# A change to a kernel

A Trainium2 kernel in raw Bass. Each change is traced through the code before it is run; then its result is given, and at the end why.

## The inputs

From the reference program:

~~~python
D_MODEL = 2048
BATCH = 1
SEQ = 512
DEPTH = 2
DEC_BATCH = 8
DEC_SEQ = 8
PAST_LEN = 2048
PAGE_SIZE = 128
A_HEADS = 16
A_KV_HEADS = 2
A_GROUP = A_HEADS // A_KV_HEADS
A_HEAD_DIM = 64
A_WIDTH = A_HEADS * A_HEAD_DIM
A_KV_WIDTH = A_KV_HEADS * A_HEAD_DIM
WINDOW = 128
CHUNK = 128
B_GROUPS = 4
B_WIDTH = D_MODEL - A_WIDTH
B_GROUP_DIM = B_WIDTH // B_GROUPS
EVEN_IN = 2 * A_WIDTH + 2 * A_KV_WIDTH + 3 * B_WIDTH
EVEN_OUT = A_WIDTH + B_WIDTH
R_HEADS = 8
R_KEY_DIM = D_MODEL // R_HEADS
R_VAL_DIM = 2 * R_KEY_DIM
R_K_WIDTH = R_HEADS * R_KEY_DIM
R_V_WIDTH = R_HEADS * R_VAL_DIM
R_CHUNK = 128
RET_IN = 2 * R_K_WIDTH + 2 * R_V_WIDTH
MEM_LEN = 256
X_HEADS = 4
X_HEAD_DIM = 128
X_WIDTH = X_HEADS * X_HEAD_DIM
N_ATTN_LAYERS = (DEPTH + 1) // 2
N_RET_LAYERS = DEPTH // 2
EPS = 1e-6
NEG_INF = -1e30
F32 = jnp.float32
kernel_name = 'hybrid_swa_gmlp_retention_step'
_drawn_inputs = setup_inputs
def setup_inputs(seed: int = 0) -> dict:
    key = jax.random.key(seed)
    ks = iter(jax.random.split(key, 32))
    def nrm(shape, scale):
        return scale * jax.random.normal(next(ks), shape, F32)
    na, nr = N_ATTN_LAYERS, N_RET_LAYERS
    return {
        'x_prompt': nrm((BATCH, SEQ, D_MODEL), 1.0),
        'x_sample': nrm((DEC_BATCH, DEC_SEQ, D_MODEL), 1.0),
        'cache_win_k': nrm((na, DEC_BATCH, WINDOW, A_KV_HEADS, A_HEAD_DIM), 1.0),
        'cache_win_v': nrm((na, DEC_BATCH, WINDOW, A_KV_HEADS, A_HEAD_DIM), 1.0),
        'state_ret': nrm((nr, DEC_BATCH, R_HEADS, R_KEY_DIM, R_VAL_DIM), 0.3),
        'cache_mem_k': nrm((DEPTH, DEC_BATCH, MEM_LEN, X_HEADS, X_HEAD_DIM), 1.0),
        'cache_mem_v': nrm((DEPTH, DEC_BATCH, MEM_LEN, X_HEADS, X_HEAD_DIM), 1.0),
        'mem_prompt': nrm((BATCH, MEM_LEN, D_MODEL), 1.0),
        'norm_mix': 1.0 + nrm((DEPTH, D_MODEL), 0.02),
        'w_in_even': nrm((na, D_MODEL, EVEN_IN), D_MODEL ** -0.5),
        'attn_sinks': nrm((na, A_HEADS), 1.0),
        'w_spatial': nrm((na, B_GROUPS, CHUNK, CHUNK), CHUNK ** -0.5),
        'b_spatial': 1.0 + nrm((na, B_GROUPS, CHUNK), 0.1),
        'norm_v_g': 1.0 + nrm((na, B_WIDTH), 0.02),
        'norm_v_b': nrm((na, B_WIDTH), 0.02),
        'w_out_even': nrm((na, EVEN_OUT, D_MODEL), EVEN_OUT ** -0.5),
        'w_in_ret': nrm((nr, D_MODEL, RET_IN), D_MODEL ** -0.5),
        'w_out_ret': nrm((nr, R_V_WIDTH, D_MODEL), R_V_WIDTH ** -0.5),
        'norm_cross': 1.0 + nrm((DEPTH, D_MODEL), 0.02),
        'norm_mem': 1.0 + nrm((DEPTH, D_MODEL), 0.02),
        'w_xq': nrm((DEPTH, D_MODEL, X_WIDTH), D_MODEL ** -0.5),
        'w_xk': nrm((DEPTH, D_MODEL, X_WIDTH), D_MODEL ** -0.5),
        'w_xv': nrm((DEPTH, D_MODEL, X_WIDTH), D_MODEL ** -0.5),
        'w_xo': nrm((DEPTH, X_WIDTH, D_MODEL), X_WIDTH ** -0.5),
        'norm_final': 1.0 + nrm((D_MODEL,), 0.02),
    }
def setup_inputs(seed=0):
    import zlib
    import numpy as np
    out = dict(_drawn_inputs(seed))
    spreads = {}
    factors = {'norm_v_g': 2.741,
     'norm_v_b': 2.874,
     'norm_cross': 8.0,
     'norm_mem': 2.803,
     'norm_final': 2.838}
    for name, (base, spread) in spreads.items():
        noise = np.random.default_rng([zlib.crc32(name.encode()), seed]).standard_normal(out[name].shape)
        drawn = base * np.exp(spread * noise) if base else spread * noise
        out[name] = __import__('jax').numpy.asarray(drawn.astype(out[name].dtype))
    for name, factor in factors.items():
        out[name] = (out[name] * factor).astype(out[name].dtype)
    return out
~~~

## The kernel

This version passes the check below. Parts that the changes do not touch are left out, as marked.

~~~python
from contextlib import ExitStack
import numpy as np
import concourse.bass as bass
from concourse import mybir
F32 = mybir.dt.float32
F32R = mybir.dt.float32r
ALU = mybir.AluOpType
ACT = mybir.ActivationFunctionType
AXX = mybir.AxisListType.X
P = 128
D = 2048
KT = D // P
SEQ = 512
DEC_B, DEC_T = 8, 8
NS = DEC_B * DEC_T
NT = SEQ // P
AH, AD, AG = 16, 64, 8
AW = AH * AD
WIN = 128
BW = D - AW
BG = 4
EVEN_IN = 2 * AW + 2 * 128 + 3 * BW
RH, RK, RV = 8, 256, 512
XH, XD, MEM = 4, 128, 256
XW = XH * XD
EPS = 1e-6
CW = 512
GK = 2
GPC = KT // GK
RING = 4
PT = NT + 1
# ... lines 32 to 82 left out
class Lin:
    def __init__(self, c, k=0, i=0):
        self.c, self.k, self.i = c, k, i
    def at(self, d=0):
        return self.c + d + (self.k * self.i if self.k else 0)
    def quarter(self, d=0):
        return (self.c + d) // RING + ((self.k // RING) * self.i if self.k else 0)
class BankPlan:
    def __init__(self):
        self.uses, self.fulls, self.where = [0] * 8, [0] * 8, {}
    def add(self, stage, names, trips=1):
# ... lines 94 to 104 left out
def acc_uses(tag, tiles):
    return [((tag, t), t, t != tiles[-1]) for t in tiles]
ALL = list(range(NT + 1))
E_POINTS = [(2, "qT"), (6, "Kb"), (10, "Ss"), (17, "pTs"), (25, "PVs")] + \
# ... lines 109 to 114 stand in the diff
    [(5 + 9 * c, f"U{c}0") for c in range(NT)] + [(7 + 9 * c, f"U{c}1") for c in range(NT)] + \
    [(p, f"W{b}0") for b, p in enumerate((3, 8, 12, 17, 21, 26, 30, 35))] + \
    [(p + 1, f"W{b}1") for b, p in enumerate((3, 8, 12, 17, 21, 26, 30, 35))]
RC_DRAINS = [(p + 3 if n[0] == "O" else p, n) for p, n in RC_POINTS]
RA_POINTS = [(4, "M00"), (8, "M01"), (12, "M02"), (18, "M10"), (22, "M11"), (26, "M12")]
RZ_POINTS = [(2 + 3 * n, name) for n, (_, name) in enumerate(RA_POINTS)]
# ... lines 121 to 124 left out
def make_plan():
    plan = BankPlan()
    plan.groups = {}
    plan.xt, plan.st = {}, {}
    state = Bag()
    state.g, state.xt, state.st, state.hi = 0, 0, 0, 0
    def weights(stage, chunks):
        plan.groups[stage] = state.g
        state.g += GPC * chunks
    def xt(stage, batches):
        plan.xt[stage] = state.xt
# ... lines 136 to 139 left out
    plan.hi = {}
    def highs(stage, n):
        plan.hi[stage] = state.hi
        state.hi += n
    def sqrt(stage, n):
        plan.st[stage] = state.st
        state.st += n
# ... lines 147 to 149 left out
    for c in range(4):
        plan.add("mem", acc_uses(c, [2 * (c // 2), 2 * (c // 2) + 1]))
    sqrt("n0", 1)
    xt("n0", 18)
    weights("even", 11)
    plan.add("kvq", [(n, b, s) for c in range(3) for n, b, s in acc_uses(c, ALL)])
# ... lines 156 to 163 stand in the diff
    weights("eout", 4)
    plan.add("eout", acc_uses("acc", ALL), trips=4)
    for layer in range(2):
        s = f"x{layer}"
        sqrt(s, 1)
# ... lines 169 to 198 left out
    plan.total = state.g
    return plan
PLAN = make_plan()
def build(nc, I, O, consts, rdec_d, zmask_d, x_scratch, mix_scratch):
    plan = PLAN
    with ExitStack() as ctx:
# ... lines 205 to 215 left out
        stat = sb("stat", [P, 96])
        bn = sb("bn", [P, 12])
# ... lines 218 to 222 left out
        def C(name, rows=P):
            o, w = COFF[name]
            return cst[0:rows, o:o + w]
# ... lines 226 to 239 left out
        X = R2[:, 0:5 * D].rearrange("p (t n) -> p t n", n=D)
        Z = R1[:, 0:5 * D].rearrange("p (t n) -> p t n", n=D)
        xg = Z
        c = Carve(R2, 5 * D)
        gbc, _, diag = c.take(D), c.take(512), c.take(NT + 1, P)
# ... lines 245 to 248 left out
        KV, SG = c.take(5, 256), c.take(5, AW)
        qst, qT, kT = c.take(NT, P), c.take(SEQ), c.take(SEQ + NS)
        S = c.take(2, 260)
        pT, qTs, oTs = c.take(4, P), c.take(DEC_B, 64), c.take(AG, NS)
        qs, kTs, Kraw, Vraw = c.take(64), c.take(WIN + NS), c.take(P), c.take(P)
        Ss, pTs = c.take(196), c.take(2 * P)
        wsT, wsTs = c.take(BG, P), c.take(BG, NS)
        bs, bss, sinkb, sinkr = c.take(BG), c.take(BG), c.take(AH), c.take(1)
# ... lines 257 to 263 stand in the diff
        Px, cpT, Ox, Sb = c.take(XH, MEM), c.take(8, P), c.take(XW), c.take(CW)
        c = Carve(R2, 5 * D)
        KVb = c.take(3, 2, XW)
        Vb = [qc[:, 0:2], qc[:, 2:4], Vm, KVb[:, 0], KVb[:, 1], KVb[:, 2],
# ... lines 268 to 284 left out
        squares_done, var_ready, std_ready = sem("squares_done"), sem("var_ready"), sem("std_ready")
        xn_ready, xt_hi_ready, stat_zero = sem("xn_ready"), sem("xt_hi_ready"), sem("stat_zero")
# ... lines 287 to 292 left out
        kb_in, vn_ready, small_in, ln_in = sem("kb_in"), sem("vn_ready"), sem("small_in"), sem("ln_in")
        ws_zeroed, ws_ready, sg_ready = sem("ws_zeroed"), sem("ws_ready"), sem("sg_ready")
# ... lines 295 to 298 left out
        v_in = [sem(f"values_in{b}") for b in range(DEC_B)]
# ... lines 300 to 305 left out
        def is_free(stage, name, i=0):
            b, n, _ = use(stage, name, i)
            return free[b], n + 1
        def is_full(stage, name, i=0):
            b, _, m = use(stage, name, i)
            return full[b], m + 1
        def is_drained(stage, name, i=0):
            b, n, _ = use(stage, name, i)
            return free[b], n + 2
        def was_full(stage, name, i=0):
# ... lines 316 to 328 left out
        def rows(t):
            return P if t < NT else NS
        block = ctx.enter_context(nc.Block())
        @block.sync
        def _(sp):
            def group(L, g, w, k0, col, width=CW):
                if not (L.k == 0 and L.c + g < RING):
                    sp.wait_ge(lo_ready, L.at(g - RING + 1))
                src = w.rearrange("(k p) n -> p k n", p=P)[:, k0:k0 + GK, bass.ds(col, width)]
                sp.dma_start(raw[:, g % RING, :, 0:width], src).then_inc(raw_loaded[g % RING], 16)
            def chunk(L, w, col, width=CW, k0=0):
                for g in range(GPC):
                    group(L, g, w, k0 + GK * g, col, width)
# ... lines 342 to 362 left out
            def chunk_a(L, h):
                for g in range(GPC):
                    sp.wait_ge(lo_ready, L.at(g - RING + 1))
                    for n, loaded in enumerate((raw_loaded, keys_loaded)):
                        src = wr.rearrange("(k p) n -> p k n", p=P)[:, GK * g:GK * g + GK, bass.ds(n * RH * RK + RK * h, RK)]
# ... lines 368 to 380 left out
            for t in ALL:
# ... lines 382 to 385 left out
                dst = O.y_prompt[0, t * P:(t + 1) * P, :] if t < NT else O.y_sample.rearrange("b t d -> (b t) d")
# ... lines 387 to 398 left out
        def _(pe):
# ... lines 400 to 430 left out
            def xt_tile(stage, t, at, src):
                per, m = (4, P) if t < NT else (8, NS)
                for q in range(KT // per):
                    pe.wait_ge(*is_free(stage, ("xt", at + q)))
                    bk = bank_of(stage, ("xt", at + q))
                    for k in range(per):
                        mm = tp(bk[:, k * m:(k + 1) * m], src[0:m, (q * per + k) * P:(q * per + k + 1) * P], m)
                    mm.then_inc(FULL(stage, ("xt", at + q)), 1)
# ... lines 439 to 447 left out
            def norm(stage, first_xn):
                for t in ALL:
                    pe.wait_ge(xn_ready, first_xn + t + 1)
                    norm_tile(stage, 4 * t, xg[:, t], diag[:, t], rows(t))
# ... lines 452 to 484 left out
            pe.wait_ge(ws_ready, 1)
# ... lines 486 to 490 left out
            def window_step(stage, j, i, name):
                pe.wait_ge(*is_free(stage, name, i))
                bk = bank_of(stage, name)
                kind = name.rstrip("0123")
# ... lines 495 to 507 left out
                elif kind == "QK":
                    ks = 0 if b else P
                    for kv in range(2):
                        if kv:
                            pe.drain()
# ... lines 513 to 538 left out
            def window_steps(stage, j, i, step):
                for point, name in E_POINTS:
                    if point == step:
                        window_step(stage, j, i, name)
            for pair in range(4):
                stage = f"pair{pair}"
# ... lines 545 to 551 stand in the diff
                            pe.wait_ge(*is_free("mixv", (t, q)))
                            bk = bank_of("mixv", (t, q))
                            for g in (2 * q, 2 * q + 1):
                                lhs = wsT[:, g] if t < NT else wsTs[0:NS, g]
                                mm = pe.matmul(bk[0:rows(t), (g % 2) * 256:(g % 2) * 256 + 256], lhs,
                                               Z[0:rows(t), t, AW + 256 * g:AW + 256 * g + 256], start=True, stop=True)
# ... lines 558 to 768 left out
            L = base + GPC + 3 * GPC * h
# ... lines 770 to 776 left out
            for half in range(2):
                L = plan.groups["rout"] + 4 * GPC * half
# ... lines 779 to 783 left out
        def _(act):
# ... lines 785 to 795 left out
            def chunk(L, groups=GPC, g0=0, between=None, evac=None):
                for g in range(groups):
                    if between:
                        between(range(PT * g, PT * (g + 1)))
                    if evac and g == groups - 1:
                        evac()
                    hi(L, g0 + g + RING)
            def copy(dst, src, **kw):
                return act.activation(dst, src, ACT.Copy, **kw)
            def xt_hi(stage, n, t, q):
                act.wait_ge(*is_full(stage, ("xt", n)))
                bk = bank_of(stage, ("xt", n))
                if t < NT:
                    dst = xh[:, 4 * q:4 * q + 4, t * P:(t + 1) * P]
                    src = bk[:, :].rearrange("p (k n) -> p k n", n=P)
                else:
                    dst = xs[:, 8 * q:8 * q + 8, 0:NS]
                    src = bk[:, :].rearrange("p (k n) -> p k n", n=NS)
# ... lines 814 to 820 left out
            def squares(src, tiles, junk):
                for t in tiles:
                    r = rows(t)
                    act.drain()
                    act.activation(junk[0:r, :], src[0:r, t], ACT.Square, accum_out=sq[0:r, t, 0:1]).then_inc(squares_done, 1)
            def chunk_squares(stage, tag, i, n):
                for t in ALL:
# ... lines 828 to 831 left out
                    act.drain()
            def sqrt(n, cols):
                act.wait_ge(var_ready, n + 1)
                act.activation(stat[:, 16:16 + cols], stat[:, 8:8 + cols], ACT.Sqrt).then_inc(std_ready, 1)
            def load_gain(g, xn_before):
                if xn_before:
                    act.wait_ge(xn_ready, xn_before)
                act.dma_start(gbc, g.partition_broadcast(P)).then_inc(g_in, 16)
            def load_x(scratch):
                for t in range(NT):
                    src = x_scratch[t * P:(t + 1) * P, :] if scratch else I.x_prompt[0, t * P:(t + 1) * P, :]
                    act.dma_start(X[:, t], src).then_inc(x_in, 16)
                src = x_scratch[SEQ:SEQ + NS, :] if scratch else I.x_sample.rearrange("b t d -> (b t) d")
                act.dma_start(X[0:NS, NT], src).then_inc(x_in, 16)
            act.dma_start(cst[:, :], consts).then_inc(consts_in, 16)
            for m in range(2):
                act.dma_start(memX[:, m], I.mem_prompt[0, m * P:(m + 1) * P, :]).then_inc(mem_in, 16)
# ... lines 849 to 867 left out
            def mem_evac(ch):
                l = ch // 2
                if ch >= 2:
                    act.wait_ge(mem_stored[ch % 2], 32)
                for m in range(2):
                    t = 2 * l + m
                    if m == 0:
                        act.wait_ge(*is_full("mem", (ch, t)))
                        bk = bank_of("mem", (ch, t))
                    else:
                        act.wait_ge(w_used, plan.groups["mem"] + GPC * (ch + 1))
                        bk = bank[t]
                    copy(memKV[:, ch % 2, m], bk[:, :]).then_inc(FREE("mem", (ch, t)), 1)
                act.drain()
                out = (O.mem_k_prompt, O.mem_v_prompt)[ch % 2]
                for m in range(2):
                    act.dma_start(out[l, 0, m * P:(m + 1) * P].rearrange("m h d -> m (h d)"), memKV[:, ch % 2, m]).then_inc(mem_stored[ch % 2], 16)
            for ch in range(4):
                chunk(Lin(plan.groups["mem"] + GPC * ch), evac=lambda: mem_evac(ch))
            sqrt(plan.st["n0"], 5)
# ... lines 888 to 905 stand in the diff
                    act.wait_ge(*is_full("kvq", (ch, t)))
                    bk = bank_of("kvq", (ch, t))
                    if ch == 0:
                        ins = copy(KV[:, t], bk[:, 0:256])
                    else:
# ... lines 911 to 917 stand in the diff
            act.wait_ge(*is_full("epre", "kTs"))
            bk = bank_of("epre", "kTs")
            copy(kTs[:, WIN:WIN + NS], bk[:, 0:NS]).then_inc(FREE("epre", "kTs"), 1)
            act.wait_ge(*is_full("epre", "qTs"))
            bk = bank_of("epre", "qTs")
            copy(qTs.rearrange("p b (g t) -> p g b t", t=DEC_T), bk[:, :].rearrange("p (g b t) -> p g b t", g=AG, t=DEC_T))\
# ... lines 924 to 928 left out
            act.drain()
            for out, cache, o in ((O.win_k_sample, I.cache_win_k, 0), (O.win_v_sample, I.cache_win_v, P)):
                act.dma_start(out[0, :, 0:WIN - DEC_T].rearrange("b w k d -> b (w k d)"),
                              cache[0, :, DEC_T:WIN].rearrange("b w k d -> b (w k d)")).then_inc(outs_done, 16)
                for b in range(DEC_B):
                    act.dma_start(out[0, b, WIN - DEC_T:WIN].rearrange("w k d -> w (k d)"), KV[b * DEC_T:(b + 1) * DEC_T, NT, o:o + P])\
# ... lines 935 to 942 stand in the diff
                if kind == "QK":
                    act.drain()
                    act.wait_ge(neg_ready, 4 * j + (b + 1))
                    ks = 0 if b else P
                    for kv in range(2):
                        ins = act.activation(S[:, kv, ks:257], S[:, kv, ks:257], ACT.Exp, bias=stat[:, 24 + kv:25 + kv],
                                             accum_out=stat[:, 26 + kv:27 + kv])
                    ins.then_inc(p_ready, 1)
# ... lines 951 to 954 left out
                elif kind != "PV":
                    act.wait_ge(*is_full(stage, name, i))
                    bk = bank_of(stage, name)
                    if kind == "qT":
                        ins = copy(qT, bk[:, :])
                    elif kind == "Kb":
                        ins = copy(kTs[:, 0:P], bk[:, 0:P])
                    elif kind == "pT":
                        src = bk[:, :].rearrange("p (a n) -> p a n", n=P)
                        ins = copy(pT, src) if b else copy(pT[:, 1:4:2], src[:, 1:4:2])
                    elif kind == "pTs":
                        copy(pTs[:, 0:P], bk[:, 0:P])
                        ins = copy(pTs[0:NS, P:2 * P], bk[0:NS, P:2 * P])
                    else:
                        ins = copy(oTs.rearrange("p g (b t) -> p g b t", t=DEC_T)[:, :, j], bk[:, 0:NS].rearrange("p (g t) -> p g t", t=DEC_T))
                    ins.then_inc(FREE(stage, name), 1)
            def window_steps(stage, j, i, steps):
# ... lines 972 to 977 stand in the diff
                    bk = bank_of(stage, (tag, t))
                    if t >= 2:
                        act.wait_ge(gated, 5 * n + (t - 1))
# ... lines 981 to 986 stand in the diff
                if pair == 2:
                    return
# ... lines 989 to 994 stand in the diff
                        ins = act.activation(SG[:, t, bass.ds(CW * i, CW)], bk[:, :], ACT.Silu)
                    ins.then_inc(FREE(stage, ("acc", t)), 1)
                if pair == 1:
                    act.wait_ge(*is_drained(stage, ("acc", NT), i))
                    g = SG[0:NS, NT, bass.ds(CW * i, CW)]
                    act.activation(g, g, ACT.Silu).then_inc(sg_ready, 1)
            for pair in range(4):
                stage = f"pair{pair}"
                with act.Fori(0, 2) as i:
                    j = 2 * pair + i
                    for dst, src in ((Kraw, I.cache_win_k), (Vraw, I.cache_win_v)):
                        act.dma_start(dst, src[0].rearrange("b w k d -> b w (k d)")[j]).then_inc(kb_in, 16)
                    chunk(Lin(base + GPC * (3 + 2 * pair), GPC, i),
# ... lines 1008 to 1014 stand in the diff
                        r = rows(t)
                        for q in range(2):
                            act.wait_ge(*is_full("mixv", (t, q)))
                        if t == NT:
                            act.wait_ge(vn_out, 16)
                        for g in range(BG):
                            bias = bs[:, g:g + 1] if t < NT else bss[0:r, g:g + 1]
                            ins = act.activation(Z[0:r, t, AW + 256 * g:AW + 256 * g + 256],
                                                 bank_of("mixv", (t, g // 2))[0:r, (g % 2) * 256:(g % 2) * 256 + 256], ACT.Identity, bias=bias)
                            if g % 2:
                                ins.then_inc(FREE("mixv", (t, g // 2)), 1)
# ... lines 1026 to 1032 left out
            def cross(l):
# ... lines 1034 to 1037 left out
                act.wait_ge(xn_ready, 9 + 10 * l + 1)
                act.dma_start(KVb[:, 0], O.mem_k_prompt[l, 0].rearrange("(m p) h d -> p m (h d)", p=P)).then_inc(cross_in, 16)
                def load_k(b):
                    s = (b + 1) % 3
                    act.dma_start(KVb[:, s], I.cache_mem_k[l, b].rearrange("(m p) h d -> p m (h d)", p=P)).then_inc(k_in[s], 16)
                def load_v(b):
                    act.dma_start(Vb[b], I.cache_mem_v[l, b].rearrange("(m p) h d -> p m (h d)", p=P)).then_inc(v_in[b], 16)
# ... lines 1045 to 1066 left out
                for t in range(NT):
# ... lines 1068 to 1070 left out
                    for h in range(XH):
                        bk = bank[2 * (t % 2) + h // 2]
                        ins = act.activation(Px[:, h], bk[:, (h % 2) * MEM:(h % 2 + 1) * MEM], ACT.Exp, scale=XD ** -0.5,
                                             bias=stat[:, 56 + 4 * (t % 2) + h:57 + 4 * (t % 2) + h],
                                             accum_out=stat[:, 48 + 4 * (t % 2) + h:49 + 4 * (t % 2) + h])
                        if h % 2:
                            ins.then_inc(FREE(st, f"S{t}{h // 2}"), 1)
# ... lines 1078 to 1100 left out
                for half in range(2):
                    ins = act.activation(Px[:, half], bk[:, half * MEM:(half + 1) * MEM], ACT.Exp, scale=XD ** -0.5,
# ... lines 1103 to 1136 left out
            def load_state(h, b):
                src = I.state_ret[0].rearrange("b h (k p) e -> b h p k e", p=P)[b, h]
# ... lines 1139 to 1170 left out
            def mixed_step(stage, h, i, name):
# ... lines 1172 to 1178 left out
                else:
                    dst, src = mt[:, :, SEQ:SEQ + NS], bk[:, 0:2 * NS].rearrange("p (k n) -> p k n", k=2)
# ... lines 1181 to 1184 left out
            def load_mix(half, g):
                k = slice(GK * g, GK * g + GK)
                src = mix_scratch[KT * half + GK * g:KT * half + GK * g + GK].rearrange("k p n -> p k n")
# ... lines 1188 to 1214 left out
            L = Lin(base + 2 * GPC + 3 * GPC * h)
# ... lines 1216 to 1249 left out
            for t in (1, 3):
                copy(xg[:, t], xg[:, t], scale=stat[:, 32 + t:33 + t]).then_inc(y_act, 1)
        @block.vector
        def _(v):
            def do(ins):
                v.drain()
                return ins
            def newton(dst, var, std, tmp):
                do(v.reciprocal(dst, std))
                do(v.tensor_tensor(tmp, dst, dst, ALU.mult))
                do(v.scalar_tensor_tensor(tmp, tmp, -0.5, var, ALU.mult, ALU.mult))
                do(v.tensor_scalar(tmp, tmp, 1.5, None, ALU.add))
                do(v.tensor_tensor(dst, dst, tmp, ALU.mult))
            def rms_scales(n, squares, cols):
                v.wait_ge(squares_done, squares)
                do(v.tensor_reduce(stat[:, 0:cols], sq[:, 0:cols], AXX, ALU.add))
                do(v.tensor_scalar(stat[:, 8:8 + cols], stat[:, 0:cols], 1.0 / D, EPS, ALU.mult, ALU.add).then_inc(var_ready, 1))
                v.wait_ge(std_ready, n + 1)
                newton(stat[:, 32:32 + cols], stat[:, 8:8 + cols], stat[:, 16:16 + cols], stat[:, 40:40 + cols])
            def scale_tile(t):
                return v.tensor_scalar(diag[:, t], ident, stat[:, 32 + t:33 + t], None, ALU.mult)
            def xt_lo(stage, n, t, q):
# ... lines 1272 to 1277 left out
                else:
                    k = slice(8 * q, 8 * q + 8)
                    do(v.tensor_tensor(xs[:, k, NS:2 * NS], bk[:, :].rearrange("p (k n) -> p k n", n=NS), xs[:, k, 0:NS].bitcast(F32),
                                       ALU.subtract).then_inc(FREE(stage, ("xt", n)), 1))
            def xt_tile(stage, n0, t):
                for q in range(4 if t < NT else 2):
                    xt_lo(stage, n0 + q, t, q)
            def norm(stage):
                for t in ALL:
                    scale_tile(t).then_inc(xn_ready, 1)
                v.drain()
                for t in ALL:
                    xt_tile(stage, 4 * t, t)
            def sample_sum(dst, bk, ins_sem, width=CW):
                do(v.tensor_copy(dst, bk[0:NS, 0:width]))
                do(v.tensor_tensor(dst, bk[NS:2 * NS, 0:width], dst, ALU.add).then_inc(ins_sem, 1))
            v.memset(sq[:, :, :], 0.0)
            v.memset(stat[:, 0:88], 1.0).then_inc(stat_zero, 1)
            for b in range(8):
                v.memset(bn[:, b:b + 1], 0.0).then_inc(free[b], 1)
            v.drain()
# ... lines 1299 to 1302 left out
            for l in range(2):
                if l == 1:
                    v.wait_ge(g_in, 32)
                for m in range(2):
                    if l == 1:
                        v.wait_ge(*is_full("mem", ("xt", 4 * m + 3)))
                    do(v.tensor_tensor(memG[:, m], memX[:, m], gbc, ALU.mult).then_inc(xn_ready, 1))
                for m in range(2):
                    for q in range(4):
# ... lines 1312 to 1331 stand in the diff
                f = FREE("kvq", (ch, NT))
                if ch == 0:
                    sample_sum(KV[0:NS, NT], bank[NT], f, 256)
                else:
                    z = Z[0:NS, NT, 0:AW].rearrange("p (g k d) -> p k g d", g=AG, k=2)[:, ch - 1]
# ... lines 1337 to 1342 stand in the diff
            v.wait_ge(*is_drained("epre", "kT"))
            slope, dist = C("slope"), C("dist")
            def e_stage(stage, j, i):
                v.wait_ge(*was_full(stage, "qT", i))
                src = Z[:, 0:NT, 0:AW].rearrange("p t (k n) -> p t k n", k=2)[:, :, :, bass.ds(AD * j, AD)]
                v.tensor_copy(qst.rearrange("p t (k d) -> p t k d", k=2), src)
                do(v.tensor_copy(qs, qTs[:, j]).then_inc(q_staged, 1))
            def window_step(stage, j, i, name):
                kind = name.rstrip("0123")
                b = int(name[-1]) if kind in ("QK", "RD", "PV") else 0
                if kind == "QK":
# ... lines 1354 to 1357 left out
                    for kv in range(2):
                        ins = v.scalar_tensor_tensor(S[:, kv, ks:256], dist[:, ks:256], slope[:, bass.ds(AG * kv + j, 1)],
                                                     bk[:, kv * 256 + ks:kv * 256 + 256], ALU.mult, ALU.add)
                    ins.then_inc(FREE(stage, name), 1)
# ... lines 1362 to 1367 stand in the diff
                elif kind == "PV":
                    v.wait_ge(*is_full(stage, name, i))
                    bk = bank_of(stage, name)
                    dst = Z[:, b, 0:AW].rearrange("p (k n) -> p k n", k=2)[:, :, bass.ds(AD * j, AD)]
                    do(v.tensor_tensor(dst, bk[:, 0:P].rearrange("p (k d) -> p k d", k=2),
                                       rden[:, b % 2].unsqueeze(2).to_broadcast([P, 2, AD]), ALU.mult).then_inc(FREE(stage, name), 1))
                elif kind == "Ss":
# ... lines 1375 to 1378 left out
                    v.tensor_tensor(Ss[:, WIN:WIN + NS], bk[:, WIN:WIN + NS], cst[:, bass.ds(o - DEC_T * j, NS)], ALU.add)\
                        .then_inc(FREE(stage, name), 1)
                    do(v.tensor_copy(Ss[:, 192:193], sinkr))
                    do(v.tensor_reduce(stat[:, 37:38], Ss[:, 0:193], AXX, ALU.max))
                    do(v.tensor_scalar(stat[:, 28:29], stat[:, 37:38], -1.0, None, ALU.mult).then_inc(sneg_ready, 1))
                elif kind == "Sr":
# ... lines 1385 to 1390 stand in the diff
                    d = dst(t)
                    do(v.tensor_tensor(d, d, buf[:, t % 2], ALU.mult).then_inc(gated, 1))
                v.wait_ge(w_used, L.at(GPC))
                sample_sum(sbuf[0:NS, :], bank[NT], FREE(stage, (tag, NT)))
                v.wait_ge(sil_ready, n + 1)
                d = dst(NT)
                do(v.tensor_tensor(d, d, sbuf[0:NS, :], ALU.mult).then_inc(gated, 1))
            for pair in range(4):
                stage = f"pair{pair}"
                if pair == 2:
                    for q in range(2):
                        v.wait_ge(*is_drained("mixv", (NT, q)))
                with v.Fori(0, 2) as i:
                    j = 2 * pair + i
# ... lines 1405 to 1410 stand in the diff
                    cols = bass.ds(AW + CW * i, CW)
                    if pair == 0:
                        v.wait_ge(w_used, L.at(GPC))
                        sample_sum(Z[0:NS, NT, cols], bank[NT], FREE(stage, ("acc", NT)))
                    elif pair == 1:
                        v.wait_ge(w_used, L.at(GPC))
                        sample_sum(SG[0:NS, NT, bass.ds(CW * i, CW)], bank[NT], FREE(stage, ("acc", NT)))
                    elif pair == 2:
                        for t in range(NT):
                            v.wait_ge(*is_full(stage, ("acc", t), i))
                            bk = bank_of(stage, ("acc", t))
                            do(v.tensor_tensor(Z[:, t, cols], bk[:, :], Z[:, t, cols], ALU.mult).then_inc(FREE(stage, ("acc", t)), 1))
                        v.wait_ge(w_used, L.at(GPC))
                        sample_sum(sils[0:NS, :], bank[NT], FREE(stage, ("acc", NT)))
                        do(v.tensor_tensor(Z[0:NS, NT, cols], Z[0:NS, NT, cols], sils[0:NS, :], ALU.mult))
                    else:
                        gate_mul(stage, "acc", i, i, L, lambda t: Z[0:rows(t), t, cols], sil, sils)
                if pair == 0:
# ... lines 1429 to 1450 stand in the diff
            zs = Z[0:NS, NT, 0:AW].rearrange("p (k g d) -> p g k d", k=2, d=AD)
            gs = SG[0:NS, NT].rearrange("p (k g d) -> p g k d", k=2, d=AD)
            for n in range(2):
                v.wait_ge(*is_full("epost", f"o{n}"))
# ... lines 1455 to 1461 left out
            def residual(stage, tag, i, L, cols, groups, gained=False):
                for t in ALL:
# ... lines 1464 to 1470 left out
                    do(v.tensor_tensor(x, bank[t][0:r, :], x, ALU.add).then_inc(FREE(stage, (tag, t)), 1))
# ... lines 1472 to 1480 left out
            def cross(l):
# ... lines 1482 to 1487 left out
                def neg(t):
# ... lines 1489 to 1492 left out
                    do(v.tensor_scalar(stat[:, 56 + 4 * (t % 2):60 + 4 * (t % 2)], stat[:, 64:68], -scale, None, ALU.mult).then_inc(cneg, 1))
                neg(0)
                for t in range(NT):
# ... lines 1496 to 1505 left out
                    do(v.tensor_tensor(Ox.rearrange("p (h n) -> p h n", n=P), bk[:, :].rearrange("p (h n) -> p h n", n=P),
                                       stat[:, 80:84].unsqueeze(2).to_broadcast([P, XH, P]), ALU.mult).then_inc(FREE(st, f"PV{t}"), 1))
# ... lines 1508 to 1542 left out
            def values_step(stage, h, i, name):
# ... lines 1544 to 1552 left out
                elif name == "T4":
                    v.wait_ge(*is_drained(stage, name, i))
                    for k in range(2):
                        ins = v.tensor_tensor(qz[:, k], qkT[:, k, SEQ:SEQ + NS].unsqueeze(1).to_broadcast([P, DEC_B, NS]), zm, ALU.mult)
# ... lines 1557 to 1665 left out
def kernel(**inputs):
# ... lines 1667 to 1670 left out
    arrays, I, O = {}, Bag(), Bag()
# ... lines 1672 to 1674 left out
        I.w_in_ret, I.w_out_ret, I.norm_cross, I.norm_mem, I.w_xq, I.w_xk, I.w_xv, I.w_xo, I.norm_final = [
            nc.dram_tensor(f"in_{n}", given[n].shape, F32, kind="ExternalInput").ap() for n in _INS]
# ... lines 1677 to 1682 left out
        aps.append(nc.dram_tensor(name, a.shape, F32, kind="ExternalInput").ap())
# ... lines 1684 to 1686 left out
    x_scratch = nc.dram_tensor("x_scratch", (SEQ + NS, D), F32).ap()
    mix_scratch = nc.dram_tensor("mix_scratch", (2 * KT, P, SEQ + NS), F32).ap()
# ... lines 1689 to 1691 left out
~~~

## The check

Each version is built for the chip and then run in the instruction-level simulator with its race detector on. The run must end, and the outputs must be finite and agree with the reference within bounds. A version can fail by a data race, a semaphore race, a deadlock, NaN or inf, wrong values, a read of memory that it has not written, or a refusal by the build. The simulator fills memory that was never written with NaN and refuses most reads of bytes that still belong to an earlier tile. The race detector takes semaphore waits and drains, with what follows from them, as order. Queue order serves between TensorE's matmuls and transposes, except in the row-tile case below; on another engine it does not order a compute instruction's write after an earlier compute instruction's read, whatever the distance. It also counts as data races, when nothing orders them, two engines on one PSUM bank and 32-partition quadrant, reads included; two matmuls from different row tiles of one tiling mode into one bank and quadrant; and two Pool instructions in which different Q7 cores both read or both write the same 16 partitions, the cores being counted from each operand's start partition. A wait on an engine's compute instruction covers its earlier compute instructions. Most reads of SBUF or PSUM bytes last written under another tensor's name are refused, padding included.

## Change 1, to the kernel above

~~~diff
--- before.py
+++ after.py
@@ -109,6 +109,7 @@
     [(7 + 8 * b, f"QK{b}") for b in range(NT)] + [(11 + 8 * b, f"pT{b}") for b in range(NT)] + \
     [(13 + 8 * b, f"PV{b}") for b in range(NT)]
 E_POINTS.sort()
+LN_POINTS = [16, 32]
 E_BANK = dict(qT=5, Kb=7, Ss=7, pTs=7, PVs=7, QK=5, pT=6, PV=7)
 RB_POINTS = [(2 + 4 * c, f"T{c}") for c in range(NT)] + [(5 + 4 * c, f"ST{c}") for c in range(NT)] + [(18, "T4"), (22, "ST4")]
 RC_POINTS = [(2, "OI")] + [(4 + 9 * c, f"O{c}") for c in range(NT)] + \
@@ -156,8 +157,8 @@
     plan.add("epre", [("kT", 5, True), ("kTs", 6, True), ("qTs", 7, True), ("wsT", 5, True)])
     for pair in range(4):
         plan.add(f"pair{pair}", [(n, E_BANK[n.rstrip("0123")], True) for _, n in E_POINTS] + acc_uses("acc", ALL), trips=2)
-        if pair == 0:
-            sqrt("ln", 1)
+        if pair == 1:
+            sqrt("ln", 5)
             plan.add("mixv", [((t, q), 5 + q, True) for t in ALL for q in range(2)])
     plan.add("epost", [("o0", 5, True), ("o1", 6, True)])
     xt("zt", 18)
@@ -257,7 +258,7 @@
         rden = c.take(2, 2)
         sil, sils = c.take(2, CW), c.take(CW)
         gate_area = SG.rearrange("p t n -> p (t n)")
-        lng, lnb = gate_area[:, 0:BW], gate_area[:, BW:2 * BW]
+        lng, lnb = SG[:, 0:2, CW:], SG[:, 2:4, CW:]
         wraw = gate_area[:, 0:BG * P].rearrange("p (g n) -> p g n", n=P)
         c = Carve(R1)
         qc, cqT, ckT, Vm = c.take(5, XW), c.take(XH, SEQ + NS), c.take(XH, MEM), c.take(2, XW)
@@ -545,7 +546,7 @@
                 with pe.Fori(0, 2) as i:
                     gemm(Lin(base + GPC * (3 + 2 * pair), GPC, i), stage, "acc", i,
                          between=lambda step: window_steps(stage, 2 * pair + i, i, step))
-                if pair == 0:
+                if pair == 1:
                     for t in ALL:
                         pe.wait_ge(vn_ready, t + 1)
                         for q in range(2):
@@ -888,18 +889,27 @@
             xt_all("n0", ALL)
             act.wait_ge(xn_ready, 9)
             act.wait_ge(ws_zeroed, 1)
-            for dst, src in ((wraw, I.w_spatial[0].rearrange("g i j -> i g j")), (sinkb, I.attn_sinks[0].partition_broadcast(P)),
-                             (bs, I.b_spatial[0].rearrange("g i -> i g"))):
-                act.dma_start(dst, src, allow_slow_non_contiguous=True).then_inc(small_in, 16)
-            for b in range(DEC_B):
-                r = slice(b * DEC_T, (b + 1) * DEC_T)
-                for g in range(BG):
-                    act.dma_start(wsTs[r, g, r], I.w_spatial[0, g, 0:DEC_T, 0:DEC_T].rearrange("t j -> j t"),
+            def small_loads(n):
+                if n == 0:
+                    for dst, src in ((wraw, I.w_spatial[0].rearrange("g i j -> i g j")), (sinkb, I.attn_sinks[0].partition_broadcast(P)),
+                                     (bs, I.b_spatial[0].rearrange("g i -> i g"))):
+                        act.dma_start(dst, src, allow_slow_non_contiguous=True).then_inc(small_in, 16)
+                elif n < 16 and n % 2 == 0:
+                    for hd in (n, n + 1):
+                        act.dma_start(sinkr[hd * DEC_T:(hd + 1) * DEC_T, :], I.attn_sinks[0, hd:hd + 1].partition_broadcast(DEC_T))\
+                            .then_inc(small_in, 16)
+                elif n >= GPC * 2:
+                    b = n - GPC * 2
+                    r = slice(b * DEC_T, (b + 1) * DEC_T)
+                    for g in range(BG):
+                        act.dma_start(wsTs[r, g, r], I.w_spatial[0, g, 0:DEC_T, 0:DEC_T].rearrange("t j -> j t"),
+                                      allow_slow_non_contiguous=True).then_inc(small_in, 16)
+                    act.dma_start(bss[r, :], I.b_spatial[0, :, 0:DEC_T].rearrange("g t -> t g"),
                                   allow_slow_non_contiguous=True).then_inc(small_in, 16)
-                act.dma_start(bss[r, :], I.b_spatial[0, :, 0:DEC_T].rearrange("g t -> t g"),
-                              allow_slow_non_contiguous=True).then_inc(small_in, 16)
-            for hd in range(AH):
-                act.dma_start(sinkr[hd * DEC_T:(hd + 1) * DEC_T, :], I.attn_sinks[0, hd:hd + 1].partition_broadcast(DEC_T)).then_inc(small_in, 16)
+                if n == 1:
+                    for hd in range(2):
+                        act.dma_start(sinkr[hd * DEC_T:(hd + 1) * DEC_T, :], I.attn_sinks[0, hd:hd + 1].partition_broadcast(DEC_T))\
+                            .then_inc(small_in, 16)
             base = plan.groups["even"]
             def kvq_evac(ch):
                 for t in range(NT):
@@ -911,7 +921,7 @@
                         ins = copy(Z[:, t, (ch - 1) * CW:ch * CW], bk[:, :], scale=AD ** -0.5)
                     ins.then_inc(FREE("kvq", (ch, t)), 1)
             for ch in range(3):
-                chunk(Lin(base + GPC * ch), evac=lambda: kvq_evac(ch))
+                chunk(Lin(base + GPC * ch), between=lambda steps: small_loads(GPC * ch + steps[0] // PT), evac=lambda: kvq_evac(ch))
             act.wait_ge(*is_full("epre", "kT"))
             bk = bank_of("epre", "kT")
             copy(kT[:, 0:SEQ], bk[:, :]).then_inc(FREE("epre", "kT"), 1)
@@ -935,8 +945,8 @@
                         .then_inc(outs_done, 16)
             for out, o in ((O.win_k_prompt, 0), (O.win_v_prompt, P)):
                 act.dma_start(out[0, 0].rearrange("w k d -> w (k d)"), KV[:, NT - 1, o:o + P]).then_inc(outs_done, 16)
-            act.dma_start(lng, I.norm_v_g[0].partition_broadcast(P)).then_inc(ln_in, 16)
-            act.dma_start(lnb, I.norm_v_b[0].partition_broadcast(P)).then_inc(ln_in, 16)
+            act.dma_start(lng, I.norm_v_g[0].partition_broadcast(P).rearrange("p (a n) -> p a n", a=2)).then_inc(ln_in, 16)
+            act.dma_start(lnb, I.norm_v_b[0].partition_broadcast(P).rearrange("p (a n) -> p a n", a=2)).then_inc(ln_in, 16)
             def window_step(stage, j, i, name):
                 kind = name.rstrip("0123")
                 b = int(name[-1]) if kind in ("QK", "pT", "PV") else 0
@@ -972,6 +982,10 @@
                 for point, name in E_POINTS:
                     if point in steps:
                         window_step(stage, j, i, name)
+                if stage == "pair1":
+                    for n, point in enumerate(LN_POINTS):
+                        if point in steps:
+                            norm_sqrt(2 * i + (n + 1))
             def gate_evac(stage, tag, i, n, buf, sbuf):
                 for t in range(NT):
                     act.wait_ge(*is_full(stage, (tag, t), i))
@@ -981,6 +995,9 @@
                     act.activation(buf[:, t % 2], bk[:, :], ACT.Silu).then_inc(FREE(stage, (tag, t)), 1)
                 act.wait_ge(*is_drained(stage, (tag, NT), i))
                 act.activation(sbuf[0:NS, :], sbuf[0:NS, :], ACT.Silu).then_inc(sil_ready, 1)
+            def norm_sqrt(n):
+                act.wait_ge(var_ready, plan.st["ln"] + n + 1)
+                act.activation(stat[:, 36:37], stat[:, 35:36], ACT.Sqrt).then_inc(std_ready, 1)
             def pair_evac(stage, pair, i):
                 if pair == 3:
                     return gate_evac(stage, "acc", i, i, sil, sils)
@@ -989,6 +1006,8 @@
                 for t in range(NT):
                     act.wait_ge(*is_full(stage, ("acc", t), i))
                     bk = bank_of(stage, ("acc", t))
+                    if pair == 1 and t == 0:
+                        act.wait_ge(vn_ready, 2 * i + 3)
                     if pair == 0:
                         ins = copy(Z[:, t, bass.ds(AW + CW * i, CW)], bk[:, :])
                     else:
@@ -1008,7 +1027,8 @@
                           between=lambda steps: window_steps(stage, j, i, steps),
                           evac=lambda: pair_evac(stage, pair, i))
                 if pair == 0:
-                    sqrt(plan.st["ln"], 5)
+                    norm_sqrt(0)
+                if pair == 1:
                     act.wait_ge(vn_ready, 5)
                     act.dma_start(O.chunk_v[0].rearrange("b t n -> (b t) n"), Z[0:NS, NT, AW:D]).then_inc(vn_out, 16)
                     for t in ALL:
@@ -1312,20 +1332,20 @@
                         xt_lo("mem", 8 * l + 4 * m + q, 2 * l + m, q)
             rms_scales(plan.st["n0"], 7, 5)
             v.wait_ge(g_in, 48)
+            for t in range(NT):
+                do(v.tensor_tensor(xg[:, t], X[:, t], gbc, ALU.mult))
+            for t in range(NT):
+                scale_tile(t).then_inc(xn_ready, 1)
+            v.drain()
             for t in ALL:
-                r = rows(t)
-                if t == NT:
+                if t == 2:
                     for n in range(2):
                         v.wait_ge(mem_stored[n], 64)
-                do(v.tensor_tensor(xg[0:r, t], X[0:r, t], gbc[0:r], ALU.mult))
-            norm("n0")
+                    v.tensor_tensor(xg[0:NS, NT], X[0:NS, NT], gbc[0:NS], ALU.mult)
+                    do(scale_tile(NT))
+                    do(v.tensor_copy(stat[0:NS, 88:89], stat[0:NS, 0:1]).then_inc(xn_ready, 1))
+                xt_tile("n0", 4 * t, t)
             do(v.memset(wsTs, 0.0).then_inc(ws_zeroed, 1))
-            v.wait_ge(small_in, 16 * (3 + DEC_B * (BG + 1) + AH))
-            for g in range(BG):
-                do(v.tensor_tensor(wsTs[0:NS, g], wsTs[0:NS, g], C("smask", NS), ALU.mult))
-            for g in range(BG):
-                ins = v.tensor_tensor(wraw[:, g], wraw[:, g], C("tril"), ALU.mult)
-            do(ins.then_inc(ws_ready, 1))
             base = plan.groups["even"]
             for ch in range(3):
                 v.wait_ge(w_used, Lin(base + GPC * ch).at(GPC))
@@ -1337,6 +1357,12 @@
                     do(v.tensor_copy(z, bank[NT][0:NS, :].rearrange("p (g d) -> p g d", d=AD)))
                     do(v.tensor_tensor(z, bank[NT][NS:2 * NS, :].rearrange("p (g d) -> p g d", d=AD), z, ALU.add))
                     do(v.tensor_scalar(z, z, AD ** -0.5, None, ALU.mult).then_inc(f, 1))
+            v.wait_ge(small_in, 16 * (3 + DEC_B * (BG + 1) + AH))
+            for g in range(BG):
+                ins = v.tensor_tensor(wraw[:, g], wraw[:, g], C("tril"), ALU.mult)
+            do(ins.then_inc(ws_ready, 1))
+            for g in range(BG):
+                do(v.tensor_tensor(wsTs[0:NS, g], wsTs[0:NS, g], C("smask", NS), ALU.mult))
             for t in range(NT):
                 v.wait_ge(*is_drained("kvq", (2, t)))
             v.wait_ge(*is_drained("epre", "qTs"))
@@ -1362,6 +1388,9 @@
                     do(v.tensor_copy(S[:, :, 256:257], sinkb.rearrange("p (k g) -> p k g", k=2)[:, :, bass.ds(j, 1)]))
                     do(v.tensor_reduce(stat[:, 30:32], S[:, :, ks:257], AXX, ALU.max))
                     do(v.tensor_scalar(stat[:, 24:26], stat[:, 30:32], -1.0, None, ALU.mult).then_inc(neg_ready, 1))
+                elif kind == "LN":
+                    n = int(name[-1])
+                    layer_norm(2 * i + (n + 1), 2 * i + n, P)
                 elif kind == "RD":
                     v.wait_ge(p_ready, 4 * j + (b + 1))
                     do(v.reciprocal(rden[:, b % 2], stat[:, 26:28]))
@@ -1385,6 +1414,19 @@
                     v.wait_ge(sexp_done, j + 1)
                     do(v.reciprocal(stat[:, 38:39], stat[:, 29:30]))
                     do(v.tensor_scalar(Ss[:, 0:192], Ss[:, 0:192], stat[:, 38:39], None, ALU.mult).then_inc(sp_ready, 1))
+            def layer_norm(n, t, r):
+                z = Z[0:r, bass.ds(t, 1), AW:D].rearrange("p a (b n) -> p (a b) n", b=2) if not isinstance(t, int) else \
+                    Z[0:r, t, AW:D].rearrange("p (b n) -> p b n", b=2)
+                for q in range(2):
+                    v.bn_stats(bn[0:r, 6 * q:6 * q + 6], z[:, q])
+                v.drain()
+                do(v.bn_aggr(stat[0:r, 70:72], bn[0:r, :]))
+                do(v.tensor_scalar(stat[0:r, 35:36], stat[0:r, 71:72], EPS, None, ALU.add).then_inc(var_ready, 1))
+                v.wait_ge(std_ready, plan.st["ln"] + 1 + n)
+                newton(stat[0:r, 34:35], stat[0:r, 35:36], stat[0:r, 36:37], stat[0:r, 32:33])
+                do(v.tensor_scalar(z, z, stat[0:r, 70:71], stat[0:r, 34:35], ALU.subtract, ALU.mult))
+                do(v.tensor_tensor(z, z, lng[0:r], ALU.mult))
+                do(v.tensor_tensor(z, z, lnb[0:r], ALU.add).then_inc(vn_ready, 1))
             def gate_mul(stage, tag, i, n, L, dst, buf, sbuf):
                 for t in range(NT):
                     v.wait_ge(*is_drained(stage, (tag, t), i))
@@ -1405,6 +1447,8 @@
                     e_stage(stage, j, i)
                     tasks = sorted([(p, n) for p, n in E_POINTS if n not in ("qT", "Kb")] + [(14, "Sr")] +
                                    [(12 + 8 * b, f"RD{b}") for b in range(NT)])
+                    if pair == 1:
+                        tasks = sorted(tasks + [(p - 1, f"LN{n}") for n, p in enumerate(LN_POINTS)])
                     for _, n in tasks:
                         window_step(stage, j, i, n)
                     L = Lin(base + GPC * (3 + 2 * pair), GPC, i)
@@ -1429,22 +1473,7 @@
                     for t in range(NT):
                         v.wait_ge(*is_drained(stage, ("acc", t), 1))
                     v.wait_ge(ln_in, 32)
-                    for t in ALL:
-                        r = rows(t)
-                        for q in range(2):
-                            v.bn_stats(bn[0:r, 6 * q:6 * q + 6], Z[0:r, t, AW + CW * q:AW + CW * (q + 1)])
-                        v.drain()
-                        do(v.bn_aggr(stat[0:r, 70 + 2 * t:72 + 2 * t], bn[0:r, :]))
-                    var = stat[:, 70:80].rearrange("p (t a) -> p t a", a=2)[:, :, 1]
-                    do(v.tensor_scalar(stat[:, 8:13], var, EPS, None, ALU.add).then_inc(var_ready, 1))
-                    v.wait_ge(std_ready, plan.st["ln"] + 1)
-                    newton(stat[:, 32:37], stat[:, 8:13], stat[:, 16:21], stat[:, 40:45])
-                    for t in ALL:
-                        r = rows(t)
-                        z = Z[0:r, t, AW:D]
-                        do(v.tensor_scalar(z, z, stat[0:r, 70 + 2 * t:71 + 2 * t], stat[0:r, 32 + t:33 + t], ALU.subtract, ALU.mult))
-                        do(v.tensor_tensor(z, z, lng[0:r, :], ALU.mult))
-                        do(v.tensor_tensor(z, z, lnb[0:r, :], ALU.add).then_inc(vn_ready, 1))
+                    layer_norm(0, NT, NS)
             v.wait_ge(sg_ready, 2)
             for t in range(NT):
                 do(v.tensor_tensor(Z[:, t, 0:AW], Z[:, t, 0:AW], SG[:, t], ALU.mult).then_inc(z_ready, 1))
~~~

### Trace

1. Hunks in order.
- `LN_POINTS = [16, 32]`: new step points.
- Plan: `sqrt("ln", 5)` and `mixv` (banks 5, 6) move from pair 0 to pair 1.
- `lng`, `lnb` become `SG[:, 0:2, CW:]` and `SG[:, 2:4, CW:]`.
- PE: the spatial matmuls move after pair 1.
- ACT: small loads (`wraw`, `sinkb`, `bs`, `sinkr`, `wsTs`, `bss`; `small_in`) are spread over the 24 kvq groups.
- ACT: the `lng`/`lnb` loads take a 3-D shape.
- ACT `window_steps`: in pair 1, `norm_sqrt` runs after the E_POINTS loop (`var_ready`, `std_ready`, stat 35 and 36).
- ACT `pair_evac`: waits `vn_ready`. After pair 0 comes `norm_sqrt(0)`, after pair 1 the mixv evacuation.
- Vector: the n0 norm is reordered (`xg`, `diag`, stat 88, `xn_ready`), and the `wraw`/`wsTs` masking moves after kvq.
- Vector: `LN0` and `LN1` become window tasks in pair 1. `layer_norm` replaces the block after pair 0, which now does only the sample tile.

2. Small loads: does the total still reach the wait `16 * (3 + DEC_B * (BG + 1) + AH)` = 16·59? n = 8·ch + g. n=0 gives 3. n=1 gives heads 0 and 1, and even n from 2 to 14 give heads 2 to 15, so 16 in all. n=16 to 23 give 8 batches of 5, so 40. The sum is 59. The `wsTs` loads follow `act.wait_ge(ws_zeroed, 1)`. The count closes.

3. n0 norm: does `xn_ready` still reach 9? The memory part gives 4. `scale_tile(t).then_inc(xn_ready, 1)` adds 4, and the `tensor_copy` to stat 88 adds the ninth. That copy comes after `do(scale_tile(NT))`, whose drain covers the `xg[0:NS, NT]` product as well. PE needs 9 only for tile 4, and Vector issues the ninth before `xt_tile` of tile 2, so no cycle forms. The copy's source, `stat[0:NS, 0:1]`, was written by the `rms_scales` reduce.

4. `lng`/`lnb` against Silu: does the gate overwrite the gains early? Trip 0 of pair 1 writes `SG[:, t, 0:512]`, which is disjoint from `CW:`. Trip 1 writes columns 512 to 1023 after `act.wait_ge(vn_ready, 2 * i + 3)` = 5. The sample tile makes vn 1 and tiles 0 to 3 make 2 to 5, so all uses of the gains precede. `wraw` is SG row 0, columns 0 to 511, and no longer overlaps `lng`.

5. Spatial matmuls: PE waits `vn_ready >= t + 1`, yet tile t is now vn t+2. Is tile 0 read too soon? Bank 5 was last freed by Vector's QK3 in trip 1, after tiles 0, 1 and 2 in Vector's order. Tiles 1 and later need bank 5 freed by ACT's mixv evacuation, which follows `act.wait_ge(vn_ready, 5)`. The data order holds despite the shifted count.

6. Sample norm after pair 0: Vector's `layer_norm(0, NT, NS)` raises `var_ready`. ACT's `norm_sqrt(0)` stands directly after ACT's pair 0 loop, with no wait on a later Vector result. It raises `std_ready` to st+1 and Vector goes on. The full-height read of stat 35 finds values from the earlier newton over columns 32 to 36. This handshake closes.

7. Pair 1, trip 0 (i=0, j=2), Vector order. The QK points are 7+8b: 7, 15, 23, 31. The added tasks are `(p - 1, f"LN{n}")` = (15, "LN0") and (31, "LN1"). Does LN0 come before or after QK1 at point 15? Tuples sort by name on a tie, and "LN0" < "QK1". The Vector order is therefore QK0 (7), PV0 and the others up to 14, LN0 (15), QK1 (15).
LN0 calls `layer_norm(1, 0, P)`: it raises `var_ready` to st+2, then blocks on `v.wait_ge(std_ready, plan.st["ln"] + 1 + n)` = st+2. ACT has given only st+1, from `norm_sqrt(0)`.

8. The same trip on ACT. `chunk` calls `between(range(PT * g, PT * (g + 1)))` with PT=5. At g=3 the steps are 15 to 19. `window_steps` first walks all of E_POINTS: QK1 (15), Ss and pTs (17), pT1 (19). Only then does `if stage == "pair1"` reach point 16 and `norm_sqrt(1)`.
QK1 on ACT does `act.wait_ge(neg_ready, 4 * j + (b + 1))` = 8+2 = 10. Vector raises `neg_ready` once per QK: 8 from pair 0 and 9 from QK0 of this trip. The tenth is the last line of Vector's QK1, which stands after LN0.

9. Can anything else break the ring? `std_ready` rises only in ACT's stream, and ACT sits at QK1. `neg_ready` is raised in Vector's QK, and Vector sits in LN0. Each engine takes its own stream in order; the Trainium skill states that the ScalarE and VectorE queues are strict FIFO and that engines meet only through semaphores. ACT therefore cannot pass its QK1 wait to reach `norm_sqrt(1)`, and Vector cannot pass its `std_ready` wait to reach QK1. ACT waits for Vector's QK1, which waits behind LN0, which waits for ACT's `norm_sqrt(1)`.

10. Would the second point fare better? LN1 sits at 31 beside QK3 (31). ACT at g=6 takes steps 30 to 34 and also does QK3 before `norm_sqrt(2)`. It has the same cycle.

11. Remaining places. `wsTs` is masked after `ws_ready` is raised, but PE first reads it in mixv after `vn_ready` 5, which follows on Vector. The plan adds `mixv` after pair 1, matching the streams. In `layer_norm`, `z` has shape [128, 2, 512] under a symbolic tile index and agrees with `lng[0:r]`; no refusal shows in the printed lines.

12. Weighing: steps 2 to 6 close, and no earlier race was found in the printed lines. The cycle of steps 7 to 9 is met in pair 1's first trip on every schedule, since it depends only on program order within two engines. The forecast is a run that stops there, with ACT waiting on `neg_ready` 10 and Vector on `std_ready` st+2.

Verdict before the run: it deadlocks (chance of passing: 3 in 100).

### Result

The version deadlocked.

~~~text
DeadlockException: Deadlock detected!
simulate(): machine quiescent with 27 timeline(s) still parked — deadlock:
  core 0 I-10474: parked on SemWait { wait: SyncWait { sync_type: semaphore, id: 147, ant_name: Some("neg_ready"), wait_mode: sem_ge_reg, wait_value: None, wait_reg: Some("Activation_tmp_10471") }, receive_overhead_ns: 8 }
  core 0 I-1133: parked on SemWait { wait: SyncWait { sync_type: semaphore, id: 108, ant_name: Some("hi_ready"), wait_mode: sem_ge_reg, wait_value: None, wait_reg: Some("Pool_tmp_1130") }, receive_overhead_ns: 35 }
  core 0 I-13221: parked on SemWait { wait: SyncWait { sync_type: semaphore, id: 134, ant_name: Some("std_ready"), wait_mode: sem_ge_reg, wait_value: None, wait_reg: Some("DVE_tmp_13218") }, receive_overhead_ns: 7 }
  core 0 I-15829: parked on SemWait { wait: SyncWait { sync_type: semaphore, id: 109, ant_name: Some("lo_ready"), wait_mode: sem_ge_reg, wait_value: None, wait_reg: Some("SP_tmp_309") }, receive_overhead_ns: 0 }
  core 0 I-3103: parked on SemWait { wait: SyncWait { sync_type: semaphore, id: 148, ant_name: Some("p_ready"), wait_mode: sem_ge_reg, wait_value: None, wait_reg: Some("PE_tmp_3100") }, receive_overhead_ns: 29 }
[cut]
~~~

## Trying a fix

Step 7 with step 8 found it. The `neg_ready` line is Activation's, at QK1 wanting 10; the `std_ready` line is DVE's, in LN0 wanting st+2. Pool, SP and PE are behind them. Step 10's LN1 has the same slip. Points 16 and 32 put both after their QK on Vector.

~~~diff
--- before.py
+++ after.py
@@ -1449,5 +1449,5 @@
                                    [(12 + 8 * b, f"RD{b}") for b in range(NT)])
                     if pair == 1:
-                        tasks = sorted(tasks + [(p - 1, f"LN{n}") for n, p in enumerate(LN_POINTS)])
+                        tasks = sorted(tasks + [(p, f"LN{n}") for n, p in enumerate(LN_POINTS)])
                     for _, n in tasks:
                         window_step(stage, j, i, n)
~~~

Vector now gives `neg_ready` in QK1 and QK3 before LN0 and LN1. Before `norm_sqrt(1)` ACT also passes pTs and pT1, which need Vector only up to Sr at 14 and QK1 at 15; before `norm_sqrt(2)` it passes only QK3. Tile 3 now follows QK3, but the spatial matmuls of tiles 1 to 3 still follow ACT's wait for `vn_ready` 5. The main risk is a later race that the deadlock hid. Chance of passing: 86 in 100.

The patched version passed the check.

The run confirms the reordering of `LN0` and `LN1` in the simulator; the patched version was not run on a chip. The patch cures the cycle and keeps the whole change. It gives up only normalising tiles beside QK before QK is done. That pTs and pT1 need no later Vector task was partly a guess at left-out PE lines. PE's `pe.wait_ge(vn_ready, t + 1)` could still be mended to count the tile's own norm.

## Why change 1 failed

The rule is that the waits of two in-order streams must not close a cycle: whatever one engine waits for before it answers a handshake must stand before the handshake's own wait in the other engine's stream. It comes from the code's wait order and the Trainium skill's strict FIFO for the ScalarE and VectorE queues. Before the change the norm and its `sqrt` stood after pair 0's loop on both engines, with no window wait between.

A chip would hang too (not run): the skill lists unsatisfiable semaphore waits as a cause of hangs.

The trace in hindsight. The forecast of the trace was right. Steps 7 to 9 decided it.

Step 8 errs in "Ss and pTs (17)": E_POINTS has `(10, "Ss")`, so Ss falls in the earlier group of steps 10 to 14; the group 15 to 19 holds QK1, pTs and pT1. The cycle does not depend on it.

The patched version keeps the code of steps 2 to 4, 6 and 11, so those doubts close for the simulator only. Step 9's claim about where `std_ready` rises rests partly on left-out lines.

To carry over. When a handshake between two engines is inserted into their per-step schedules, compare its place among the other waits on both sides, sort ties and the grouping of steps included: here ACT meets the QK before the handshake beside it, so Vector must do so too.
